# A change to a kernel

A Trainium2 kernel in Tile for eight cores. Each change is traced through the code before it is run; then its result is given, and at the end why.

## The reference

~~~python
import jax, jax.numpy as jnp
from jax import lax
import numpy as np
D_MODEL = 1024
BATCH = 1
SEQ = 256
DEPTH = 2
PL_DIM = 256
EPS = 1e-6
A_WIDTH = 512
A_GROUPS = 8
CONV_W = 3
SB_HEADS = 8
SB_HEAD_DIM = 64
SB_WIDTH = SB_HEADS * SB_HEAD_DIM
Q_BLOCK = 128
IN_EVEN = 3 * A_WIDTH + 3 * SB_WIDTH
MIX_EVEN = A_WIDTH + SB_WIDTH
C_WIDTH = 2048
C_GROUPS = 8
C_GROUP_DIM = C_WIDTH // C_GROUPS
CHUNK = 128
N_GROUPS = 4
EXP_PER_GROUP = 8
N_EXPERTS = N_GROUPS * EXP_PER_GROUP
TOP_K = 2
D_EXPERT = 256
N_EVEN = (DEPTH + 1) // 2
N_ODD = DEPTH // 2
kernel_name = "hybrid_conv_stickbreak_gmlp_hmoe"
def rmsnorm(x, g):
    xf = x.astype(jnp.float32)
    y = xf * lax.rsqrt(jnp.mean(xf * xf, axis=-1, keepdims=True) + EPS)
    return (y * g.astype(jnp.float32)).astype(x.dtype)
def short_conv_mixer(h, gb, gc, conv_w):
    z = gc * h
    kern = conv_w[:, None, :].astype(z.dtype)
    y = lax.conv_general_dilated(z, kern, window_strides=(1,), padding=[(CONV_W - 1, 0)],
                                 dimension_numbers=('NWC', 'WIO', 'NWC'),
                                 feature_group_count=A_WIDTH)
    return gb * y
def stick_breaking_attention(q, k, v):
    S = q.shape[1]
    scale = SB_HEAD_DIM ** -0.5
    outs = []
    for blk in range(S // Q_BLOCK):
        t0 = blk * Q_BLOCK
        L = t0 + Q_BLOCK
        z = jnp.einsum('bqhd,bkhd->bhqk', q[:, t0:L], k[:, :L],
                       preferred_element_type=jnp.float32) * scale
        t_idx = t0 + jnp.arange(Q_BLOCK)[:, None]
        s_idx = jnp.arange(L)[None, :]
        mask = s_idx < t_idx
        log_beta = jax.nn.log_sigmoid(z)
        log_rem = jnp.where(mask, jax.nn.log_sigmoid(-z), 0.0)
        later = lax.cumsum(log_rem, axis=3, reverse=True) - log_rem
        a = jnp.where(mask, jnp.exp(log_beta + later), 0.0)
        outs.append(jnp.einsum('bhqk,bkhd->bqhd', a.astype(v.dtype), v[:, :L]))
    return jnp.concatenate(outs, axis=1)
def even_mixer(xn, w_in, conv_w, w_out):
    B, S, _ = xn.shape
    proj = xn @ w_in
    cuts = [A_WIDTH, 2 * A_WIDTH, 3 * A_WIDTH, 3 * A_WIDTH + SB_WIDTH, 3 * A_WIDTH + 2 * SB_WIDTH]
    h, gb, gc, q, k, v = jnp.split(proj, cuts, axis=-1)
    y_a = short_conv_mixer(h, gb, gc, conv_w)
    shp = (B, S, SB_HEADS, SB_HEAD_DIM)
    y_b = stick_breaking_attention(q.reshape(shp), k.reshape(shp), v.reshape(shp))
    y = jnp.concatenate([y_a, y_b.reshape(B, S, SB_WIDTH)], axis=-1)
    return y @ w_out
def odd_mixer(xn, w_in, g_v, w_s, b_s, w_out):
    B, S, _ = xn.shape
    zc = jax.nn.gelu(xn @ w_in)
    u, v = jnp.split(zc, 2, axis=-1)
    v = rmsnorm(v, g_v)
    n_chunks = S // CHUNK
    v = v.reshape(B, n_chunks, CHUNK, C_GROUPS, C_GROUP_DIM)
    causal = jnp.tril(jnp.ones((CHUNK, CHUNK), dtype=w_s.dtype))
    w_m = w_s * causal
    gate = jnp.einsum('gts,bcsgd->bctgd', w_m, v) + b_s.T[None, None, :, :, None]
    y = u * gate.reshape(B, S, C_WIDTH)
    return y @ w_out
def hier_moe(xn, wc, bc, wf, bf, w1, w3, w2):
    B, S, D = xn.shape
    T = B * S
    xt = xn.reshape(T, D)
    pc = jax.nn.softmax((xt @ wc + bc).astype(jnp.float32), axis=-1)
    pg, gi = lax.top_k(pc, 1)
    lf = (xt @ wf + bf).astype(jnp.float32).reshape(T, N_GROUPS, EXP_PER_GROUP)
    idx = jnp.broadcast_to(gi[:, :, None], (T, 1, EXP_PER_GROUP))
    lf_sel = jnp.take_along_axis(lf, idx, axis=1)[:, 0]
    pf = jax.nn.softmax(lf_sel, axis=-1)
    wtop, ei = lax.top_k(pf, TOP_K)
    wtop = wtop / jnp.sum(wtop, axis=-1, keepdims=True)
    gates = pg * wtop
    eid = gi * EXP_PER_GROUP + ei
    comb = jnp.sum(jax.nn.one_hot(eid, N_EXPERTS, dtype=jnp.float32) * gates[..., None], axis=1)
    comb = comb.astype(xt.dtype)
    y = jnp.zeros_like(xt)
    for e in range(N_EXPERTS):
        he = jax.nn.silu(xt @ w1[e]) * (xt @ w3[e])
        y = y + comb[:, e:e + 1] * (he @ w2[e])
    return y.reshape(B, S, D)
def _nrm(k, shape, scale):
    return jax.random.normal(k, shape, jnp.float32) * scale
def _gain(k, shape):
    return 1.0 + 0.02 * jax.random.normal(k, shape, jnp.float32)
def setup_float32(seed: int = 0) -> dict:
    key = jax.random.key(0)
    ks = jax.random.split(key, 24)
    D = D_MODEL
    return {
        "x": _nrm(ks[0], (BATCH, SEQ, D), 1.0),
        "p": _nrm(ks[1], (DEPTH, BATCH, SEQ, PL_DIM), 1.0),
        "norm_mix": _gain(ks[2], (DEPTH, D)),
        "norm_ffn": _gain(ks[3], (DEPTH, D)),
        "norm_pl": _gain(ks[4], (DEPTH, D)),
        "final_norm": _gain(ks[5], (D,)),
        "w_in_even": _nrm(ks[6], (N_EVEN, D, IN_EVEN), D ** -0.5),
        "conv_w_even": _nrm(ks[7], (N_EVEN, CONV_W, A_WIDTH), CONV_W ** -0.5),
        "w_out_even": _nrm(ks[8], (N_EVEN, MIX_EVEN, D), MIX_EVEN ** -0.5),
        "w_in_odd": _nrm(ks[9], (N_ODD, D, 2 * C_WIDTH), D ** -0.5),
        "g_v_odd": _gain(ks[10], (N_ODD, C_WIDTH)),
        "w_s_odd": _nrm(ks[11], (N_ODD, C_GROUPS, CHUNK, CHUNK), CHUNK ** -0.5),
        "b_s_odd": 1.0 + _nrm(ks[12], (N_ODD, C_GROUPS, CHUNK), 0.02),
        "w_out_odd": _nrm(ks[13], (N_ODD, C_WIDTH, D), C_WIDTH ** -0.5),
        "router_c": _nrm(ks[14], (DEPTH, D, N_GROUPS), D ** -0.5),
        "router_c_b": _nrm(ks[15], (DEPTH, N_GROUPS), 0.01),
        "router_f": _nrm(ks[16], (DEPTH, D, N_EXPERTS), D ** -0.5),
        "router_f_b": _nrm(ks[17], (DEPTH, N_EXPERTS), 0.01),
        "moe_w1": _nrm(ks[18], (DEPTH, N_EXPERTS, D, D_EXPERT), D ** -0.5),
        "moe_w3": _nrm(ks[19], (DEPTH, N_EXPERTS, D, D_EXPERT), D ** -0.5),
        "moe_w2": _nrm(ks[20], (DEPTH, N_EXPERTS, D_EXPERT, D), D_EXPERT ** -0.5),
        "w_pe": _nrm(ks[21], (DEPTH, PL_DIM, D), PL_DIM ** -0.5),
        "w_pg": _nrm(ks[22], (DEPTH, D, D), D ** -0.5),
    }
def reference_float32(x, p, norm_mix, norm_ffn, norm_pl, final_norm,
              w_in_even, conv_w_even, w_out_even,
              w_in_odd, g_v_odd, w_s_odd, b_s_odd, w_out_odd,
              router_c, router_c_b, router_f, router_f_b,
              moe_w1, moe_w3, moe_w2, w_pe, w_pg):
    h = x
    for i in range(DEPTH):
        j = i // 2
        xn = rmsnorm(h, norm_mix[i])
        if i % 2 == 0:
            h = h + even_mixer(xn, w_in_even[j], conv_w_even[j], w_out_even[j])
        else:
            h = h + odd_mixer(xn, w_in_odd[j], g_v_odd[j], w_s_odd[j], b_s_odd[j], w_out_odd[j])
        xn = rmsnorm(h, norm_ffn[i])
        h = h + hier_moe(xn, router_c[i], router_c_b[i], router_f[i], router_f_b[i],
                         moe_w1[i], moe_w3[i], moe_w2[i])
        gate = jax.nn.sigmoid(rmsnorm(h, norm_pl[i]) @ w_pg[i])
        h = h + gate * (p[i] @ w_pe[i])
    return rmsnorm(h, final_norm)
_drawn_inputs = setup_float32
def setup_float32(seed=0):
    import zlib
    import numpy as np
    out = dict(_drawn_inputs(seed))
    spreads = {}
    factors = {'norm_pl': 34.405,
     'final_norm': 7.271,
     'g_v_odd': 25.588,
     'b_s_odd': 17.959,
     'router_c_b': 24.66,
     'router_f_b': 3.669}
    for name, (base, spread) in spreads.items():
        noise = np.random.default_rng([zlib.crc32(name.encode()), seed]).standard_normal(out[name].shape)
        drawn = base * np.exp(spread * noise) if base else spread * noise
        out[name] = __import__('jax').numpy.asarray(drawn.astype(out[name].dtype))
    for name, factor in factors.items():
        out[name] = (out[name] * factor).astype(out[name].dtype)
    return out
def setup_inputs():
    return {k: jnp.asarray(v).astype(jnp.bfloat16) for k, v in setup_float32(0).items()}
def reference(**inputs):
    out = reference_float32(**{k: v.astype(jnp.float32) for k, v in inputs.items()})
    return jax.tree.map(lambda v: v.astype(jnp.bfloat16), out)
~~~

## The kernel

This version passes the check below. Parts that the changes do not touch are left out, as marked.

~~~python
from concourse import mybir, bass
A3 = ("core_a", "core_b", "hbm")
BF = mybir.dt.bfloat16
F32 = mybir.dt.float32
I32 = mybir.dt.int32
ALU = mybir.AluOpType
ACT = mybir.ActivationFunctionType
AX = mybir.AxisListType.X
ENG = mybir.EngineType
GROUPS = [list(range(8))]
EPS = 1e-6
C = 64
def input_shard_spec():
    return {
        "w_out_odd": (None, A3, None),
        "w_s_odd": (None, A3, None, None),
        "b_s_odd": (None, A3, None),
        "g_v_odd": (None, A3),
        "norm_pl": (None, A3),
        "moe_w1": (None, A3, None, None),
        "moe_w3": (None, A3, None, None),
        "moe_w2": (None, A3, None, None),
# ... lines 23 to 26 left out
def kernel(tc, ins, outs):
# ... lines 28 to 30 left out
    with tc.sbuf_pool(name="W", bufs=1) as W, tc.psum_pool(name="P", bufs=7) as PS, \
            tc.psum_pool(name="PW", bufs=1) as PW, tc.manual_schedule(engines=order):
        def sb(name, shape, dt=BF, tag=None):
            return W.tile(shape, dt, name=name, tag=tag or name)
        def psum(shape, dt=F32):
            return PS.tile(shape, dt, name="ps", tag="ps")
        def sums(name, h=2, c=1.0):
            t = sb(name, [128, 9, h], F32)
            dve.memset(t[:, 8:9], EPS * c)
            return t
        class Loads:
            depth = 5
            def __init__(self):
                self.issued, self.waits = [], []
            def after(self, instr):
                self.waits.append(instr.ins)
            def dma_start(self, out, in_):
                d = nc.sync.dma_start(out, in_)
                if len(self.issued) >= self.depth:
                    self.waits.append(self.issued[-self.depth].ins)
                for w in self.waits:
                    tc.add_manual_dep(d.ins, w.name,
                                      mybir.DependencyInfo(mybir.DependencyClass.Sync, mybir.DependencyReason.DATA))
                self.waits = []
                self.issued.append(d)
        sy = Loads()
        x_sb = sb("x_sb", [128, 2, 1024], tag="wpg")
        xv = ins["x"][0].rearrange("(a p) d -> p a d", p=128)
        sy.dma_start(x_sb[:, 0], xv[:, 0])
        act.dma_start(x_sb[:, 1], xv[:, 1])
        rpa = sb("rpa", [32, 128])
        act.dma_start(rpa[0:16, :], ins["norm_mix"][:, :].rearrange("l (k c) -> (l k) c", c=128))
        act.dma_start(rpa[16:32, :], ins["norm_ffn"][:, :].rearrange("l (k c) -> (l k) c", c=128))
        act.preload_act_table_set("natural_log_exp_and_others")
        idle = sb("idle", [128, 512])
        dve.memset(idle[:], 0.0)
        def const(name, fill, *steps, n=128):
            t = sb(name, [128, n], F32 if name == "onesf" else BF)
            pool.memset(t[:], fill)
            for op, sign, value in steps:
                pool.affine_select(out=t[:], in_=t[:], compare_op=op, fill=value, base=0,
                                   pattern=[[sign, n]], channel_multiplier=-sign)
            return t[:]
        ident = const("ident", 0.0, (ALU.not_equal, 1, 1.0))
        pid = nc.sync.partition_id()
        vpid = dve.partition_id()
        wine = sb("wine", [128, 8, 6, 64])
        wv = ins["w_in_even"][0].rearrange("(k p) (b c) -> p k b c", p=128, b=6)
# ... lines 79 to 82 left out
        sy.depth = 7
# ... lines 84 to 96 left out
        iota_ = sb("iota", [128, 4 * C])
        pool.iota(iota_[:], pattern=[[1, 4 * C]], base=-256, channel_multiplier=0, allow_small_or_imprecise_dtypes=True)
        iota = iota_[:]
        mhalf = sb("mhalf", [128, 2], F32)
        pool.memset(mhalf[:], -0.5)
        zc = sb("zc", [64, 258], F32)
        pool.memset(zc[:, 0:2], 0.0)
        wrf = sb("wrf", [128, 2, 8, 36])
        rb = sb("rb", [128, 2, 36])
        def load_router(q, l):
            first = q.dma_start(wrf[:, l, :, 0:4], ins["router_c"][l].rearrange("(k p) c -> p k c", p=128))
            q.dma_start(wrf[:, l, :, 4:36], ins["router_f"][l].rearrange("(k p) c -> p k c", p=128))
            return first
        tc.add_manual_dep(load_router(pool, 0).ins, sy.issued[2].ins.name,
                          mybir.DependencyInfo(mybir.DependencyClass.Sync, mybir.DependencyReason.DATA))
        pool.dma_start(rpn[0:2, :], ins["norm_pl"][:, :])
        pool.dma_start(rb[:, :, 0:4], ins["router_c_b"][:, :].partition_broadcast(128))
        pool.dma_start(rb[:, :, 4:36], ins["router_f_b"][:, :].partition_broadcast(128))
        mtri = const("mtri", 1.0, (ALU.is_ge, 1, 0.0))
        wpe = sb("wpe", [128, 2, 2, 128])
        p_sb = sb("p_sb", [128, 2, 2, 256])
        def load_pe(l):
            sy.dma_start(wpe[:, l], ins["w_pe"][l].rearrange("(k p) c -> p k c", p=128))
            sy.dma_start(p_sb[:, l], ins["p"][l, 0].rearrange("(a p) c -> p a c", p=128))
        w1 = sb("w1", [128, 4, 8, 256])
        w3 = sb("w3", [128, 4, 8, 256])
        w2 = sb("w2", [128, 4, 2, 1024])
        def moe_loads(l):
            todo = []
            def load(t, v, parts):
                n = 4 // parts
                for k in range(0, 4, n):
                    sy.dma_start(t[:, k:k + n], v[:, k:k + n])
# ... lines 130 to 134 left out
            for h in range(2):
                for e in range(4):
                    v = ins["moe_w2"][l, e].rearrange("(k p) f -> p k f", p=128)
                    hs = slice(h * 512, (h + 1) * 512)
                    def load2(parts, t=w2[:, e, :, hs], v=v[:, :, hs]):
                        n = 2 // parts
                        for k in range(0, 2, n):
                            sy.dma_start(t[:, k:k + n], v[:, k:k + n])
                    todo.append(load2)
            return todo
        def run(todo, n, parts=1):
            for _ in range(min(n, len(todo))):
                todo.pop(0)(parts)
        todo0 = moe_loads(0)
# ... lines 149 to 151 left out
        hsc = [sb(f"hsc{l}", [128, 8, 2, 128]) for l in range(2)]
# ... lines 153 to 167 left out
        pwarm = PW.tile([128, 512], F32, name="pwarm")
        def warm(src, n):
            for _ in range(n):
                pe.matmul(pwarm[:, 0:src.free_size()], lhsT=idle[:, 0:128], rhs=src, start=True, stop=True)
        def evict(i, out, in_):
            if i % 2 == 0:
                return dve.tensor_copy(out, in_)
            return act.copy(out, in_)
        half = lambda a: slice(a * 128, (a + 1) * 128)
        A2A = "R p S f -> S p R f"
        AG = "R p f -> S p R f"
        def exchanges():
            return tc.collective(replica_groups=GROUPS, shared_outs=shared, sems=32)
        with exchanges() as first_cc:
            at = [first_cc, iter(first_cc.sems)]
            def send(dst, src, pat, kind="repeat"):
                cc, sem = at[0], next(at[1])
                inc = cc.remote_dma_broadcast_einops(dst, src, remote_sem=sem, **{kind: pat})
                return lambda: cc.wait_inc(sem, inc, acquire=[dst])
            def gather_cols(dst, src):
                return send(dst[:, 0:8], src, AG)
            def table(name):
                act.preload_act_table_set(name)
# ... lines 191 to 220 left out
            def proj(t, p0, c0, m):
                for k in range(8):
                    pe.matmul(t[p0:p0 + m, :], lhsT=wf[:, k, c0:c0 + m], rhs=xT[:, k], start=k == 0, stop=k == 7)
# ... lines 224 to 252 left out
            x_own = sb("x_own", [128, 2, 128])
            gmix1 = sb("gmix1", [128, 1], F32)
            cols = sb("cols", [128, 16], F32)
            coln = sb("coln", [128, 16], F32)
# ... lines 257 to 277 left out
            for a in range(2):
                dve.tensor_scalar(v_sb[:, a], pv[:, a], r0[:, a:a + 1], None, ALU.mult)
            pe.matmul(z[1][:], lhsT=uinc, rhs=sp[1][:], start=False, stop=True, skip_group_check=True)
            pe.matmul(z[0][:], lhsT=uinc, rhs=sp[0][:], start=False, stop=False, skip_group_check=True)
            pe.matmul(z[0][:, 128:256], lhsT=negones, rhs=sp[1][:], start=False, stop=True, skip_group_check=True)
            aT = [sb("aT0", [128, 256]), sb("aT1", [128, 128])]
            act.activation(aT[1][:], z[1][:], ACT.Exp)
            act.activation(aT[0][:], z[0][:], ACT.Exp)
            dve.scalar_tensor_tensor(yc[:], zc[:, 2:258], convw[2], yc[:], ALU.mult, ALU.add)
            dve.tensor_tensor(gb[:], pgb[:], rbc[0:64, :], ALU.mult)
            dve.tensor_tensor(ysend[0:64, :], yc[:], gb[:], ALU.mult)
            py = psum([128, 256])
            pe.matmul(py[64:128, :], lhsT=v_sb[:, 0], rhs=aT[0][:], start=True, stop=False)
            pe.matmul(py[64:128, 128:256], lhsT=v_sb[:, 1], rhs=aT[1][:], start=False, stop=True)
            act.copy(ysend[64:128, :], py[64:128, :])
            dve.tensor_copy(x_own[:], x_sb[:, :, bass.ds(vpid * 128, 128)])
            dve.tensor_copy(gmix1[:], colsa[:, bass.ds(vpid + 8, 1)])
            x_ownT = sb("x_ownT", [128, 2, 128])
            wro = [sb(f"wro{l}", [128, 36]) for l in range(2)]
            def scale_router(l):
                pool.tensor_tensor(wrf[:, l], wrf[:, l], gffn[l].unsqueeze(2).to_broadcast([128, 8, 36]), ALU.mult)
            scale_router(0)
            def gate_prep(l):
                pT = sb(f"pT{l}", [128, 2, 256], tag="pT")
                for k in range(2):
                    t = psum([128, 256], BF)
                    for a in range(2):
                        pe.transpose(t[:, half(a)], p_sb[:, l, a, half(k)], ident)
                    dve.tensor_copy(pT[:, k], t[:])
                t = psum([128, 2, 128])
                for a in range(2):
                    for k in range(2):
                        pe.matmul(t[:, a], lhsT=pT[:, k, half(a)], rhs=wpe[:, l, k], start=k == 0, stop=k == 1)
                peh = sb(f"peh{l}", [128, 2, 128], F32, tag=f"peh{l}")
                dve.tensor_scalar(peh[:], t[:], 0.5, None, ALU.mult)
                return peh
            wpg = sb("wpg", [128, 2, 8, 128])
            def load_gate(l):
                v = ins["w_pg"][l].rearrange("(k p) c -> p k c", p=128)
                for k in range(0, 8, 4):
                    sy.dma_start(wpg[:, l, k:k + 4], v[:, k:k + 4])
            wino = sb("wino", [128, 8, 2, 256])
            wiv = ins["w_in_odd"][0].rearrange("(k p) (b c) -> p k b c", p=128, b=2)
            def load_wino(b):
                for k in range(0, 8, 4):
                    sy.dma_start(wino[:, k:k + 4, b], wiv[:, k:k + 4, b, bass.ds(pid * 256, 256)])
            ws = sb("ws", [128, 128])
            gvb = sb("gvb", [128, 256])
            bs = sb("bs", [1, 2, 128])
            woo = sb("woo", [128, 2, 1024])
            def load_mixer1(todo):
                sy.dma_start(ws[:], ins["w_s_odd"][0, 0])
                run(todo, 1)
                sy.dma_start(gvb[:], ins["g_v_odd"][:, :].partition_broadcast(128).rearrange("p a b -> p (a b)"))
                run(todo, 1)
                for m in range(2):
                    sy.dma_start(bs[:, m], ins["b_s_odd"][0])
            def load_woo():
                for k in range(2):
                    sy.dma_start(woo[:, k], ins["w_out_odd"][0].rearrange("(k p) c -> p k c", p=128)[:, k])
            gfb = sb("gfb", [128, 128])
            def routing(l, Lr, mean, got_h):
# ... lines 340 to 344 left out
                for a in range(2):
                    dve.scalar_tensor_tensor(lg[:, a], Lr[:, a, 0:36], r[:, a:a + 1], rb[:, l], ALU.mult, ALU.add)
                gm = sb(f"gm{l}", [128, 2], F32)
                dve.tensor_reduce(gm[:], lg[:, :, 0:4], AX, ALU.max)
# ... lines 349 to 395 left out
            def above(l, m32, mx):
                k32 = sb(f"k32{l}", [128, 2, 32])
                dve.tensor_tensor(k32[:], m32[:], mx[:, :, 1:2].to_broadcast([128, 2, 32]), ALU.is_ge)
                return k32
            def count_max(l, k32):
                pc = psum([1, 32])
                for a in range(2):
                    pe.matmul(pc[:], lhsT=ones[:, 0:1], rhs=k32[:, a], start=a == 0, stop=a == 1)
                dve.tensor_reduce(cmax[:, l:l + 1], pc[:], AX, ALU.max)
                if l == 1:
                    cm = sb("cm", [1, 1], F32)
                    dve.tensor_reduce(cm[:], cmax[:], AX, ALU.max)
                    dve.tensor_scalar(flag[:], cm[:], float(C), None, ALU.is_gt)
            def experts(l, tag, i0, r, pos, mid, hs, gate=None):
                E = sb("E" + tag, [128, 2, 4, C], tag="E")
                io = iota[:, i0:i0 + C].unsqueeze(1).to_broadcast([128, 4, C])
                for a in range(2):
                    dve.tensor_tensor(E[:, a], io, pos[:, a].unsqueeze(2).to_broadcast([128, 4, C]), ALU.is_equal)
                if mid:
                    gate = mid[0]()
                xg = sb("xg" + tag, [128, 8, 4, C], tag="xg")
                for j in range(8):
                    t = psum([128, 4 * C])
                    for a in range(2):
                        pe.matmul(t[:], lhsT=hs[:, j, a], rhs=E[:, a].rearrange("p e c -> p (e c)"), start=a == 0, stop=a == 1)
                    o, g = xg[:, j].rearrange("p e c -> p (e c)"), gffn[l][:, j:j + 1]
                    if j % 2 == 0:
                        dve.tensor_scalar(o, t[:], g, None, ALU.mult)
                    else:
                        act.mul(o, t[:], g)
                GT = sb("GT" + tag, [128, 2, 256], tag="GT")
                gcol = sb("gcol" + tag, [128, 2], F32, tag="gcol")
                he = sb("he" + tag, [128, 4, 2, C], tag="he")
                ye = sb("ye" + tag, [128, 2, 1024], tag="ye")
                def up(e):
                    t = psum([128, 4, C])
                    for m in range(4):
                        wt = (w1, w3)[m // 2]
                        for k in range(8):
                            pe.matmul(t[:, m], lhsT=wt[:, e, k, half(m % 2)], rhs=xg[:, k, e], start=k == 0, stop=k == 7)
                    th = sb(f"th{e}" + tag, [128, 2, C], F32, tag=f"th{e}")
                    act.activation(th[:], t[:, 0:2], ACT.Silu)
                    dve.tensor_tensor(he[:, e], th[:], t[:, 2:4], ALU.mult)
                def down(q, h):
                    t2 = psum([128, 512])
                    for k in range(2):
                        for i in range(2):
                            e = 2 * q + i
                            pe.matmul(t2[i * C:(i + 1) * C, :], lhsT=he[:, e, k], rhs=w2[:, e, k, h * 512:(h + 1) * 512],
                                      start=k == 0, stop=k == 1)
                    evict(q, ye[:, q, h * 512:(h + 1) * 512], t2[:])
# ... lines 447 to 462 left out
                up(3)
                if mid:
                    mid[1]()
                for h in range(2):
                    for q in range(2):
                        down(q, h)
                for a in range(2):
                    for j0 in (0, 4):
                        t = psum([128, 4, 128])
                        for j in range(4):
                            for q in range(2):
                                pe.matmul(t[:, j], lhsT=ye[:, q, half(j0 + j)], rhs=GT[:, q, half(a)], start=q == 0, stop=q == 1)
                        yield a, j0, t
                if mid:
                    mid[2]()
            def moe(l, rt, passes, first, ahead=lambda: None):
                r, pos, sel, m32, mx, e4, e5 = rt
                snd = [sb(f"snd{l}{a}", [128, 8, 128], tag=f"snd{a}") for a in range(2)]
                got = []
                box = {}
                def mid():
                    box["gate"] = gates(l, sel, e4, e5)
                    if first:
                        box["k32"] = above(l, m32, mx)
                    return box["gate"]
                def count():
                    if first:
                        count_max(l, box["k32"])
                for n in range(passes):
                    for a, j0, t in experts(l, f"{l}", n * C, r, pos, None if n else (mid, ahead, count), hsc[l], box.get("gate")):
                        o = snd[a][:, j0:j0 + 4]
                        if n == 0:
                            sent.append(evict(j0 // 4, o, t[:]))
                        else:
                            dve.tensor_tensor(o, t[:], o, ALU.add)
                        if n == passes - 1 and j0 == 4:
                            got.append(send(land[l][a][:], snd[a][:], A2A, "rearrange"))
                return got
            def recip_rms(sall, h, name):
                s_ = sb(name + "s", [128, h], F32)
                dve.tensor_reduce(s_[:], sall[:].rearrange("p r a -> p a r"), AX, ALU.add)
                r = sb(name, [128, h], F32)
                pool.tensor_tensor(r[:], s_[:], mhalf[:, 0:h], ALU.pow)
                return r
            def gate_stage(l, hs, got, peh, done, first, todo=()):
                got2, gots, tok, rh, sq = [], [], [], [], []
                for a in range(2):
                    got[a]()
                    t = psum([128, 128])
                    pe.matmul(t[:], lhsT=hs[:, a], rhs=ident, start=True, stop=False)
                    for q in range(8):
                        pe.matmul(t[:], lhsT=ident, rhs=land[l][a][:, q], start=False, stop=q == 7)
                    h2 = sb(f"h2{l}{a}", [128, 128], tag=f"h2{a}")
                    h2_ = dve.tensor_scalar(h2[:], t[:], gpl[l], None, ALU.mult)
                    if a == 0:
                        got2.append(send(h2all[l][a][:], h2[:], AG))
                    sq.append(sb(f"sq{l}{a}", [128, 128], tag=f"sq{a}"))
                    act.activation(sq[a][:], t[:], ACT.Square, scale=1.0 / 16)
                if l == 0 and first:
                    sy.after(h2_)
                    load_woo()
                    run(todo, 1)
                ps2 = psum([128, 2])
                for a in range(2):
                    pe.matmul(ps2[:, a:a + 1], lhsT=sq[a][:], rhs=ones[:, 0:1], start=True, stop=True)
                    s2 = sb(f"s2{l}{a}", [128, 1], F32)
                    dve.tensor_copy(s2[:], ps2[:, a:a + 1])
                    gots.append(gather_cols(s2all[l][a], s2[:]))
                    if a == 0:
                        got2.append(send(h2all[l][1][:], h2[:], AG))
                    t = psum([128, 128])
                    pe.matmul(t[:], lhsT=ident, rhs=hs[:, a], start=True, stop=False)
                    for q in range(8):
                        pe.matmul(t[:], lhsT=land[l][a][:, q], rhs=ident, start=False, stop=q == 7)
                    tok.append(t)
                zt = [psum([128, 128]) for a in range(2)]
                th = [sb(f"gth{l}{a}", [128, 128], F32, tag=f"gth{a}") for a in range(2)]
                h3t = [sb(f"h3t{l}{a}", [128, 128]) for a in range(2)]
                for a in range(2):
                    gots[a]()
                    rh.append(recip_rms(s2all[l][a], 1, f"r2{l}{a}"))
                for a in range(2):
                    got2[a]()
                    for k in range(8):
                        pe.matmul(zt[a][:], lhsT=h2all[l][a][:, k], rhs=wpg[:, l, k], start=k == 0, stop=k == 7)
                    if l == 0 and a == 0:
                        warm(idle[:, 0:256], 4)
                    act.activation(th[a][:], zt[a][:], ACT.Tanh, scale=rh[a][:])
                for a in range(2):
                    gp = sb(f"gp{l}{a}", [128, 128], F32, tag=f"gp{a}")
                    dve.scalar_tensor_tensor(gp[:], th[a][:], 1.0, peh[:, a], ALU.add, ALU.mult)
                    dve.tensor_tensor(h3t[a][:], gp[:], tok[a][:], ALU.add)
                    done(a, h3t[a])
            def mean_sq(src, out, name, n):
                j = sb("j" + name, [128, src.free_size()], F32)
                return dve.scalar_tensor_tensor(j[:], src, 1.0 / n, src, ALU.mult, ALU.mult, accum_out=out)
            peh, sent = [], []
            def mixer_out(l, w, y, n, res, resT, fills, sending, sent_all):
                sndm = [sb(f"sndm{l}{a}", [128, 8, 128], tag=f"sndm{a}") for a in range(2)]
                gm_ = []
                for a in range(2):
                    for j0 in (0, 4):
                        t = psum([128, 4, 128])
                        for j in range(4):
                            for m in range(n):
                                pe.matmul(t[:, j], lhsT=w(m, j0 + j), rhs=y(m, a), start=m == 0, stop=m == n - 1)
                        sent.append(evict(j0 // 4, sndm[a][:, j0:j0 + 4], t[:]))
                    gm_.append(send(landm[l][a][:], sndm[a][:], A2A, "rearrange"))
                sy.depth = 4
                sy.after(sent[-1])
                sending(0)
                pl = psum([128, 2, 36])
                for a in range(2):
                    for j in range(8):
                        pe.matmul(pl[:, a], lhsT=sndm[a][:, j], rhs=wrf[:, l, j], start=j == 0, stop=False)
                    pe.matmul(pl[:, a], lhsT=resT(a), rhs=wro[l][:], start=False, stop=True)
                ls = sb(f"ls{l}", [128, 2, 36], F32)
                sy.after(dve.tensor_copy(ls[:], pl[:]))
                sending(1)
                gl = send(lall[l][:], ls[:], "R p a f -> S p R a f")
                s1 = sb(f"s1{l}", [128, 2], F32)
                jq = sb(f"jq{l}", [128, 2, 128], F32, tag="jq")
                hs = sb(f"hs{l}", [128, 2, 128])
                ph = [psum([128, 128]) for a in range(2)]
                warm(idle[:, 0:256], fills[0])
                for a in range(2):
                    pe.matmul(ph[a][:], lhsT=ident, rhs=res(a), start=True, stop=False)
                for a in range(2):
                    gm_[a]()
                    for q in range(8):
                        pe.matmul(ph[a][:], lhsT=landm[l][a][:, q], rhs=ident, start=False, stop=q == 7)
                    if l == 1 and a == 0:
                        table("natural_log_exp_and_others")
                    act.activation(jq[:, a], ph[a][:], ACT.Square, scale=1.0 / 32, accum_out=s1[:, a:a + 1])
                    if a == 0:
                        dve.tensor_copy(hs[:, a], ph[a][:])
                g1 = gather_cols(s1all[l], s1[:])
                L = sb(f"L{l}", [128, 2, 36], F32)
                sent.append(act.copy(hs[:, 1], ph[1][:]))
                sy.after(sent[-1])
                sent_all()
                gh = send(hall[l][:], hs[:], "R p a f -> S p R a f")
                warm(idle[:, 0:256], fills[1])
                gl()
                dve.tensor_reduce(L[:], lall[l][:].rearrange("p r a c -> p a c r"), AX, ALU.add)
                g1()
                m1 = sb(f"m1{l}", [128, 2], F32)
                dve.tensor_reduce(m1[:], s1all[l][:].rearrange("p r a -> p a r"), AX, ALU.add)
                rt = routing(l, L, m1[:], gh)
                warm(idle[:, 0:256], fills[2])
                return hs, rt
            pt = psum([128, 2, 128], BF)
            for a in range(2):
                pe.transpose(pt[:, a], x_own[:, a], ident)
            ptn = psum([128, 16], BF)
            pe.transpose(ptn[:], rpn[:], ident[0:16, 0:16])
            def early():
                dve.tensor_copy(x_ownT[:], pt[:])
                dve.tensor_copy(wro[0][:], wrf[:, 0, bass.ds(vpid, 1)].rearrange("p k c -> p (k c)"))
                dve.tensor_copy(coln[:], ptn[:])
            hs0, rt0 = mixer_out(0, lambda m, j: woe[:, half(j)], lambda m, a: ysend[:, half(a)], 1,
                                 lambda a: x_own[:, a], lambda a: x_ownT[:, a], (6, 25, 8), lambda i: (early(), run(todo0, 1, 2)) if i == 0 else run(todo0, 2, 2), lambda: run(todo0, 24))
            wm = sb("wm", [128, 128])
            cmax = sb("cmax", [1, 2], F32)
            flag = sb("flag", [1, 1], I32)
            def tail(passes, first):
                if not first:
                    run(moe_loads(0), 24)
                todo = moe_loads(1)
                if first:
                    load_pe(0)
                    load_gate(0)
                    load_wino(1)
                got = moe(0, rt0, passes, first)
                table("gelu_apprx_tanh_and_others")
                if first:
                    peh.append(gate_prep(0))
                    sy.after(sent[-1])
                    load_wino(0)
                warm(idle[:, 0:256], 4)
                got3, got3s, h3T, h3 = [], [], [], []
                def next_layer(a, h3t):
                    h3.append(h3t)
                    pt = psum([128, 128], BF)
                    pe.transpose(pt[:], h3t[:], ident)
                    h3s = sb(f"h3s{a}", [128, 128])
                    sent.append(dve.tensor_scalar(h3s[:], pt[:], gmix1[:], None, ALU.mult))
                    got3.append(send(h3all[a][:], h3s[:], AG))
                    s3 = sb(f"s3{a}", [128, 1], F32)
                    j = sb(f"j3{a}", [128, 128], F32)
                    act.activation(j[:], h3t[:], ACT.Square, scale=1.0 / 32, accum_out=s3[:])
                    got3s.append(gather_cols(s3all[0][a], s3[:]))
                    t = sb(f"h3T{a}", [128, 128])
                    act.copy(t[:], pt[:])
                    h3T.append(t)
                gate_stage(0, hs0, got, peh[0], next_layer, first, todo)
                sy.after(sent[-1])
                if first:
                    load_mixer1(todo)
                    load_router(sy, 1)
                    sy.depth = 5
                    run(todo, 6, 2)
                vg = sb("vg", [128, 2, 256])
                ssv = [sb(f"ssv{a}", [128, 1], F32) for a in range(2)]
                gv = []
                vsc = sb("vsc", [128, 2, 256])
                warm(idle[:, 0:256], 6)
                r3, dg = [], []
                def scales(a):
                    got3s[a]()
                    r3.append(recip_rms(s3all[0][a], 1, f"r3{a}"))
                def diag(a):
                    d = sb(f"dg{a}", [128, 128], F32)
                    dve.tensor_scalar(d[:], ident, r3[a][:], None, ALU.mult)
                    dg.append(d)
                def vpart(a):
                    got3[a]()
                    t = psum([128, 256])
                    for k in range(8):
                        pe.matmul(t[:], lhsT=h3all[a][:, k], rhs=wino[:, k, 1], start=k == 0, stop=k == 7)
                    act.activation(vg[:, a], t[:], ACT.Gelu_apprx_tanh, scale=r3[a][:])
                def vsums(a):
                    d = mean_sq(vg[:, a], ssv[a][:], f"v{a}", 2048)
                    gv.append(gather_cols(svall[a], ssv[a][:]))
                    return d
# ... lines 688 to 690 left out
                def spread(a):
                    t = psum([128, 128])
                    pe.matmul(t[:], lhsT=onesf, rhs=dg[a][:], start=True, stop=True)
                    act.copy(r3s[:, a], t[:])
                def umm(a):
                    t = psum([128, 2, 128])
                    for m in range(2):
                        for k in range(8):
                            pe.matmul(t[:, m], lhsT=wino[:, k, 0, half(m)], rhs=h3all[a][:, k], start=k == 0, stop=k == 7)
                    return t
                def upart(a, t):
                    dve.tensor_tensor(us[:, a], t[:], r3s[:, a].unsqueeze(1).to_broadcast([128, 2, 128]), ALU.mult)
                    act.activation(uT[:, a], us[:, a], ACT.Gelu_apprx_tanh)
                wmr = sb("wmr", [128, 2, 128])
                yT = sb("yT", [128, 2, 2, 128])
                pgt = {}
                def gated(a):
                    dve.tensor_scalar(wmr[:, a], wm[:], rv[a][:], None, ALU.mult)
                    for m in range(2):
                        pe.matmul(pgt[a][:, m], lhsT=vsc[:, a, half(m)], rhs=wmr[:, a], start=False, stop=True,
                                  skip_group_check=True)
                def biases(a):
                    pgt[a] = psum([128, 2, 128])
                    pe.matmul(pgt[a][:], lhsT=ones[0:1, :], rhs=bs[:],
                              start=True, stop=False, skip_group_check=True)
                def yout(a):
                    dve.tensor_tensor(yT[:, a], pgt[a][:], uT[:, a], ALU.mult)
                rv = []
# ... lines 719 to 733 left out
                spread(1)
                if first:
                    tw = psum([128, 128], BF)
                    pe.transpose(tw[:], ws[:], ident)
# ... lines 738 to 742 left out
                u1 = umm(1)
                if first:
                    scale_router(1)
                gated(0)
                yout(0)
                upart(1, u1)
                gated(1)
                yout(1)
                if first:
                    dve.tensor_copy(wro[1][:], wrf[:, 1, bass.ds(vpid, 1)].rearrange("p k c -> p (k c)"))
                hs1, rt = mixer_out(1, lambda m, j: woo[:, m, half(j)], lambda m, a: yT[:, a, m], 2,
                                    lambda a: h3[a][:], lambda a: h3T[a][:], (6, 25, 8), lambda i: run(todo, i, 2), lambda: run(todo, 24))
                if first:
                    load_pe(1)
                    load_gate(1)
                    sy.dma_start(gfb[:], ins["final_norm"][:].partition_broadcast(128))
                got = moe(1, rt, passes, first)
                if first:
                    peh.append(gate_prep(1))
                warm(idle[:, 0:256], 4)
                gf, gs = [], []
                def finish(a, h3t):
                    s3 = sb(f"s4{a}", [128, 1], F32)
                    j = sb(f"j4{a}", [128, 128], F32)
                    act.activation(j[:], h3t[:], ACT.Square, scale=1.0 / 32, accum_out=s3[:])
                    gs.append(gather_cols(s3all[1][a], s3[:]))
                    fo = sb(f"fo{a}", [128, 128])
                    dve.tensor_tensor(fo[:], h3t[:], gfb[:], ALU.mult)
                    gf.append(send(fall[a][:], fo[:], AG))
                gate_stage(1, hs1, got, peh[1], finish, first)
                ov = outs[0][0].rearrange("(a p) d -> p a d", p=128)
                rf = []
                for a in range(2):
                    gs[a]()
                    rf.append(recip_rms(s3all[1][a], 1, f"rf{a}"))
                for a in range(2):
                    gf[a]()
                    o = sb(f"o{a}", [128, 1024], tag=f"sndm{a}")
                    fv = fall[a][:].rearrange("p r f -> p (r f)")
                    dve.tensor_scalar(o[:, 0:832], fv[:, 0:832], rf[a][:], None, ALU.mult)
                    act.mul(o[:, 832:1024], fv[:, 832:1024], rf[a][:])
                    sy.dma_start(ov[:, a], o[:])
# ... lines 785 to 792 left out
~~~

## The check

Each version is built for the chip and then run in the instruction-level simulator with its race detector on. The run must end, and the outputs must be finite and agree with the reference within bounds. A version can fail by a data race, a semaphore race, a deadlock, NaN or inf, wrong values, a read of memory that it has not written, or a refusal by the build. The simulator fills memory that was never written with NaN and refuses most reads of bytes that still belong to an earlier tile. Tile gives a tile its slot at its first write; tiles of one tag take their slots in the order in which the code first writes them, while other ready work may be reordered; a deadlock over slots is found when the kernel is built. The race detector takes semaphore waits and drains, with what follows from them, as order. Queue order serves between TensorE's matmuls and transposes, except in the row-tile case below; on another engine it does not order a compute instruction's write after an earlier compute instruction's read, whatever the distance. It also counts as data races, when nothing orders them, two engines on one PSUM bank and 32-partition quadrant, reads included; two matmuls from different row tiles of one tiling mode into one bank and quadrant; and two Pool instructions in which different Q7 cores both read or both write the same 16 partitions, the cores being counted from each operand's start partition. A wait on an engine's compute instruction covers its earlier compute instructions. Most reads of SBUF or PSUM bytes last written under another tensor's name are refused, padding included.

## Change 1, to the kernel above

~~~diff
--- before.py
+++ after.py
@@ -61,6 +61,9 @@
         rpa = sb("rpa", [32, 128])
         act.dma_start(rpa[0:16, :], ins["norm_mix"][:, :].rearrange("l (k c) -> (l k) c", c=128))
         act.dma_start(rpa[16:32, :], ins["norm_ffn"][:, :].rearrange("l (k c) -> (l k) c", c=128))
+        rb = sb("rb", [128, 2, 36])
+        act.dma_start(rb[:, :, 0:4], ins["router_c_b"][:, :].partition_broadcast(128))
+        act.dma_start(rb[:, :, 4:36], ins["router_f_b"][:, :].partition_broadcast(128))
         act.preload_act_table_set("natural_log_exp_and_others")
         idle = sb("idle", [128, 512])
         dve.memset(idle[:], 0.0)
@@ -102,7 +105,6 @@
         zc = sb("zc", [64, 258], F32)
         pool.memset(zc[:, 0:2], 0.0)
         wrf = sb("wrf", [128, 2, 8, 36])
-        rb = sb("rb", [128, 2, 36])
         def load_router(q, l):
             first = q.dma_start(wrf[:, l, :, 0:4], ins["router_c"][l].rearrange("(k p) c -> p k c", p=128))
             q.dma_start(wrf[:, l, :, 4:36], ins["router_f"][l].rearrange("(k p) c -> p k c", p=128))
@@ -110,8 +112,9 @@
         tc.add_manual_dep(load_router(pool, 0).ins, sy.issued[2].ins.name,
                           mybir.DependencyInfo(mybir.DependencyClass.Sync, mybir.DependencyReason.DATA))
         pool.dma_start(rpn[0:2, :], ins["norm_pl"][:, :])
-        pool.dma_start(rb[:, :, 0:4], ins["router_c_b"][:, :].partition_broadcast(128))
-        pool.dma_start(rb[:, :, 4:36], ins["router_f_b"][:, :].partition_broadcast(128))
+        bs = sb("bs", [1, 2, 128])
+        for m in range(2):
+            pool.dma_start(bs[:, m], ins["b_s_odd"][0])
         mtri = const("mtri", 1.0, (ALU.is_ge, 1, 0.0))
         wpe = sb("wpe", [128, 2, 2, 128])
         p_sb = sb("p_sb", [128, 2, 2, 256])
@@ -287,8 +290,10 @@
             dve.tensor_tensor(gb[:], pgb[:], rbc[0:64, :], ALU.mult)
             dve.tensor_tensor(ysend[0:64, :], yc[:], gb[:], ALU.mult)
             py = psum([128, 256])
+            warm(idle[:, 0:256], 4)
             pe.matmul(py[64:128, :], lhsT=v_sb[:, 0], rhs=aT[0][:], start=True, stop=False)
             pe.matmul(py[64:128, 128:256], lhsT=v_sb[:, 1], rhs=aT[1][:], start=False, stop=True)
+            warm(idle[:, 0:256], 5)
             act.copy(ysend[64:128, :], py[64:128, :])
             dve.tensor_copy(x_own[:], x_sb[:, :, bass.ds(vpid * 128, 128)])
             dve.tensor_copy(gmix1[:], colsa[:, bass.ds(vpid + 8, 1)])
@@ -319,19 +324,17 @@
             wino = sb("wino", [128, 8, 2, 256])
             wiv = ins["w_in_odd"][0].rearrange("(k p) (b c) -> p k b c", p=128, b=2)
             def load_wino(b):
-                for k in range(0, 8, 4):
-                    sy.dma_start(wino[:, k:k + 4, b], wiv[:, k:k + 4, b, bass.ds(pid * 256, 256)])
+                n = 4 - 2 * b
+                for k in range(0, 8, n):
+                    sy.dma_start(wino[:, k:k + n, b], wiv[:, k:k + n, b, bass.ds(pid * 256, 256)])
             ws = sb("ws", [128, 128])
             gvb = sb("gvb", [128, 256])
-            bs = sb("bs", [1, 2, 128])
             woo = sb("woo", [128, 2, 1024])
             def load_mixer1(todo):
                 sy.dma_start(ws[:], ins["w_s_odd"][0, 0])
                 run(todo, 1)
                 sy.dma_start(gvb[:], ins["g_v_odd"][:, :].partition_broadcast(128).rearrange("p a b -> p (a b)"))
                 run(todo, 1)
-                for m in range(2):
-                    sy.dma_start(bs[:, m], ins["b_s_odd"][0])
             def load_woo():
                 for k in range(2):
                     sy.dma_start(woo[:, k], ins["w_out_odd"][0].rearrange("(k p) c -> p k c", p=128)[:, k])
@@ -419,7 +422,7 @@
                     for a in range(2):
                         pe.matmul(t[:], lhsT=hs[:, j, a], rhs=E[:, a].rearrange("p e c -> p (e c)"), start=a == 0, stop=a == 1)
                     o, g = xg[:, j].rearrange("p e c -> p (e c)"), gffn[l][:, j:j + 1]
-                    if j % 2 == 0:
+                    if j in (0, 1, 2, 4, 6):
                         dve.tensor_scalar(o, t[:], g, None, ALU.mult)
                     else:
                         act.mul(o, t[:], g)
@@ -429,10 +432,11 @@
                 ye = sb("ye" + tag, [128, 2, 1024], tag="ye")
                 def up(e):
                     t = psum([128, 4, C])
-                    for m in range(4):
-                        wt = (w1, w3)[m // 2]
-                        for k in range(8):
-                            pe.matmul(t[:, m], lhsT=wt[:, e, k, half(m % 2)], rhs=xg[:, k, e], start=k == 0, stop=k == 7)
+                    for k in range(8):
+                        for m in range(4):
+                            wt = (w1, w3)[m // 2]
+                            pe.matmul(t[:, m], lhsT=wt[:, e, k, half(m % 2)], rhs=xg[:, k, e], start=k == 0, stop=k == 7,
+                                      skip_group_check=True)
                     th = sb(f"th{e}" + tag, [128, 2, C], F32, tag=f"th{e}")
                     act.activation(th[:], t[:, 0:2], ACT.Silu)
                     dve.tensor_tensor(he[:, e], th[:], t[:, 2:4], ALU.mult)
@@ -473,8 +477,6 @@
                             for q in range(2):
                                 pe.matmul(t[:, j], lhsT=ye[:, q, half(j0 + j)], rhs=GT[:, q, half(a)], start=q == 0, stop=q == 1)
                         yield a, j0, t
-                if mid:
-                    mid[2]()
             def moe(l, rt, passes, first, ahead=lambda: None):
                 r, pos, sel, m32, mx, e4, e5 = rt
                 snd = [sb(f"snd{l}{a}", [128, 8, 128], tag=f"snd{a}") for a in range(2)]
@@ -489,7 +491,7 @@
                     if first:
                         count_max(l, box["k32"])
                 for n in range(passes):
-                    for a, j0, t in experts(l, f"{l}", n * C, r, pos, None if n else (mid, ahead, count), hsc[l], box.get("gate")):
+                    for a, j0, t in experts(l, f"{l}", n * C, r, pos, None if n else (mid, ahead), hsc[l], box.get("gate")):
                         o = snd[a][:, j0:j0 + 4]
                         if n == 0:
                             sent.append(evict(j0 // 4, o, t[:]))
@@ -497,14 +499,14 @@
                             dve.tensor_tensor(o, t[:], o, ALU.add)
                         if n == passes - 1 and j0 == 4:
                             got.append(send(land[l][a][:], snd[a][:], A2A, "rearrange"))
-                return got
+                return got, count
             def recip_rms(sall, h, name):
                 s_ = sb(name + "s", [128, h], F32)
                 dve.tensor_reduce(s_[:], sall[:].rearrange("p r a -> p a r"), AX, ALU.add)
                 r = sb(name, [128, h], F32)
                 pool.tensor_tensor(r[:], s_[:], mhalf[:, 0:h], ALU.pow)
                 return r
-            def gate_stage(l, hs, got, peh, done, first, todo=()):
+            def gate_stage(l, hs, got, peh, count, done, first, todo=()):
                 got2, gots, tok, rh, sq = [], [], [], [], []
                 for a in range(2):
                     got[a]()
@@ -513,20 +515,16 @@
                     for q in range(8):
                         pe.matmul(t[:], lhsT=ident, rhs=land[l][a][:, q], start=False, stop=q == 7)
                     h2 = sb(f"h2{l}{a}", [128, 128], tag=f"h2{a}")
-                    h2_ = dve.tensor_scalar(h2[:], t[:], gpl[l], None, ALU.mult)
+                    dve.tensor_scalar(h2[:], t[:], gpl[l], None, ALU.mult)
                     if a == 0:
                         got2.append(send(h2all[l][a][:], h2[:], AG))
                     sq.append(sb(f"sq{l}{a}", [128, 128], tag=f"sq{a}"))
                     act.activation(sq[a][:], t[:], ACT.Square, scale=1.0 / 16)
-                if l == 0 and first:
-                    sy.after(h2_)
-                    load_woo()
-                    run(todo, 1)
                 ps2 = psum([128, 2])
                 for a in range(2):
                     pe.matmul(ps2[:, a:a + 1], lhsT=sq[a][:], rhs=ones[:, 0:1], start=True, stop=True)
                     s2 = sb(f"s2{l}{a}", [128, 1], F32)
-                    dve.tensor_copy(s2[:], ps2[:, a:a + 1])
+                    s2_ = dve.tensor_copy(s2[:], ps2[:, a:a + 1])
                     gots.append(gather_cols(s2all[l][a], s2[:]))
                     if a == 0:
                         got2.append(send(h2all[l][1][:], h2[:], AG))
@@ -535,6 +533,11 @@
                     for q in range(8):
                         pe.matmul(t[:], lhsT=land[l][a][:, q], rhs=ident, start=False, stop=q == 7)
                     tok.append(t)
+                count()
+                if l == 0 and first:
+                    sy.after(s2_)
+                    load_woo()
+                    run(todo, 1)
                 zt = [psum([128, 128]) for a in range(2)]
                 th = [sb(f"gth{l}{a}", [128, 128], F32, tag=f"gth{a}") for a in range(2)]
                 h3t = [sb(f"h3t{l}{a}", [128, 128]) for a in range(2)]
@@ -557,11 +560,13 @@
                 j = sb("j" + name, [128, src.free_size()], F32)
                 return dve.scalar_tensor_tensor(j[:], src, 1.0 / n, src, ALU.mult, ALU.mult, accum_out=out)
             peh, sent = [], []
-            def mixer_out(l, w, y, n, res, resT, fills, sending, sent_all):
+            def mixer_out(l, w, y, n, res, resT, fills, sending, sent_all, between=None):
                 sndm = [sb(f"sndm{l}{a}", [128, 8, 128], tag=f"sndm{a}") for a in range(2)]
                 gm_ = []
                 for a in range(2):
                     for j0 in (0, 4):
+                        if (a, j0) == (0, 4) and between:
+                            between()
                         t = psum([128, 4, 128])
                         for j in range(4):
                             for m in range(n):
@@ -619,9 +624,9 @@
             def early():
                 dve.tensor_copy(x_ownT[:], pt[:])
                 dve.tensor_copy(wro[0][:], wrf[:, 0, bass.ds(vpid, 1)].rearrange("p k c -> p (k c)"))
-                dve.tensor_copy(coln[:], ptn[:])
+            early()
             hs0, rt0 = mixer_out(0, lambda m, j: woe[:, half(j)], lambda m, a: ysend[:, half(a)], 1,
-                                 lambda a: x_own[:, a], lambda a: x_ownT[:, a], (6, 25, 8), lambda i: (early(), run(todo0, 1, 2)) if i == 0 else run(todo0, 2, 2), lambda: run(todo0, 24))
+                                 lambda a: x_own[:, a], lambda a: x_ownT[:, a], (6, 25, 8), lambda i: (dve.tensor_copy(coln[:], ptn[:]), run(todo0, 1, 2)) if i == 0 else run(todo0, 2, 2), lambda: run(todo0, 24))
             wm = sb("wm", [128, 128])
             cmax = sb("cmax", [1, 2], F32)
             flag = sb("flag", [1, 1], I32)
@@ -633,13 +638,12 @@
                     load_pe(0)
                     load_gate(0)
                     load_wino(1)
-                got = moe(0, rt0, passes, first)
+                got, count = moe(0, rt0, passes, first)
                 table("gelu_apprx_tanh_and_others")
                 if first:
                     peh.append(gate_prep(0))
                     sy.after(sent[-1])
                     load_wino(0)
-                warm(idle[:, 0:256], 4)
                 got3, got3s, h3T, h3 = [], [], [], []
                 def next_layer(a, h3t):
                     h3.append(h3t)
@@ -655,7 +659,7 @@
                     t = sb(f"h3T{a}", [128, 128])
                     act.copy(t[:], pt[:])
                     h3T.append(t)
-                gate_stage(0, hs0, got, peh[0], next_layer, first, todo)
+                gate_stage(0, hs0, got, peh[0], count, next_layer, first, todo)
                 sy.after(sent[-1])
                 if first:
                     load_mixer1(todo)
@@ -744,22 +748,23 @@
                 if first:
                     scale_router(1)
                 gated(0)
+                warm(idle[:, 0:256], 5)
                 yout(0)
                 upart(1, u1)
-                gated(1)
-                yout(1)
-                if first:
-                    dve.tensor_copy(wro[1][:], wrf[:, 1, bass.ds(vpid, 1)].rearrange("p k c -> p (k c)"))
+                def second():
+                    gated(1)
+                    yout(1)
+                    if first:
+                        dve.tensor_copy(wro[1][:], wrf[:, 1, bass.ds(vpid, 1)].rearrange("p k c -> p (k c)"))
                 hs1, rt = mixer_out(1, lambda m, j: woo[:, m, half(j)], lambda m, a: yT[:, a, m], 2,
-                                    lambda a: h3[a][:], lambda a: h3T[a][:], (6, 25, 8), lambda i: run(todo, i, 2), lambda: run(todo, 24))
+                                    lambda a: h3[a][:], lambda a: h3T[a][:], (6, 25, 8), lambda i: run(todo, i, 2), lambda: run(todo, 24), second)
                 if first:
                     load_pe(1)
                     load_gate(1)
                     sy.dma_start(gfb[:], ins["final_norm"][:].partition_broadcast(128))
-                got = moe(1, rt, passes, first)
+                got, count = moe(1, rt, passes, first)
                 if first:
                     peh.append(gate_prep(1))
-                warm(idle[:, 0:256], 4)
                 gf, gs = [], []
                 def finish(a, h3t):
                     s3 = sb(f"s4{a}", [128, 1], F32)
@@ -769,7 +774,7 @@
                     fo = sb(f"fo{a}", [128, 128])
                     dve.tensor_tensor(fo[:], h3t[:], gfb[:], ALU.mult)
                     gf.append(send(fall[a][:], fo[:], AG))
-                gate_stage(1, hs1, got, peh[1], finish, first)
+                gate_stage(1, hs1, got, peh[1], count, finish, first)
                 ov = outs[0][0].rearrange("(a p) d -> p a d", p=128)
                 rf = []
                 for a in range(2):
~~~

### Trace

**Step 1. Hunks in order.**
- `rb` tile and its two loads move from the Pool queue to the ACT queue, near the start.
- `bs` tile and its two loads move from `load_mixer1` (SP) to the Pool queue.
- `warm(idle[:, 0:256], 4)` and `warm(..., 5)` are added around the `py` matmuls. They write `pwarm` in pool PW.
- `load_wino(b)`: the chunk is `n = 4 - 2 * b`.
- `experts`: xg column j=2 moves from ACT to DVE.
- `up(e)`: loops are swapped to k outer, m inner, with `skip_group_check=True`. It touches one `ps` bank.
- `mid[2]()` goes. `count` is returned by `moe` and called in `gate_stage`, taking one `ps` slot for `pc`.
- `load_woo` now waits on `s2_` instead of `h2_`.
- `mixer_out` gains `between`. `early()` is called before it, and the `coln` copy stays inside `sending(0)`.
- Two `warm(..., 4)` calls go and one `warm(..., 5)` is added. `second()` wraps `gated(1)`, `yout(1)` and the `wro[1]` copy.

**Step 2. `rb` and `bs`.** `rb[:, :, 0:4]` and `rb[:, :, 4:36]` together cover all 36 columns under the same name before the read `rb[:, l]` in `routing`. The two loads do not overlap. `bs[:, m]` for m=0,1 is [1,128] each, and the source `ins["b_s_odd"][0]` is [1,128] under its group shard. `biases` reads `bs[:]` later, and Tile tracks that read against the loads. The loads are plain copies, legal from either queue. `sy.issued` gets two fewer entries, but the only printed fixed index, `sy.issued[2]`, refers to an entry made earlier.

**Step 3. `load_wino`.** For b=0, n=4: k=0,4. For b=1, n=2: k=0,2,4,6. Slices `k:k + n` cover 0..8 without overlap. `depth` chains each load to an earlier one in the list, so no wait points forward.

**Step 4. Warm matmuls beside `py`.** Can they disturb `py`? `pwarm` is [128,512] F32, a 2 KiB bank of its own in PW. `py` is opened with `start=True` on [64:128, 0:256], and the second matmul adds on columns 128:256. The warm matmuls clear only the bits of `pwarm`'s bank. `idle` was zeroed by `dve.memset`. Two TensorE writes to `pwarm` are in queue order, and both use all rows.

**Step 5. xg split.** j=2 now uses `dve.tensor_scalar(o, t[:], g, ...)` with one PSUM input and a per-partition F32 column, the form already used for j=0.

**Step 6. `up(e)`.** `t = psum([128, 4, C])` holds 4*64*4 = 1024 bytes per partition, so all four m share one bank. Each `t[:, m]` is 64 columns on partitions 0..127, thus all four quadrants. The order is now:
- k=0, m=0, start=True: clears the bank's bits, writes columns 0..63, sets their bits.
- k=0, m=1, start=True: clears the bank's bits again, including columns 0..63, then writes 64..127.
- k=0, m=2, start=True: clears again, leaving bits only on 128..191.
- k=0, m=3, start=True: clears again, leaving bits only on 192..255.
- k=1, m=0, start=False: bits of 0..63 are clear. Does it add?

The Trainium skill's PSUM page says that one `first_mm` clears the whole 2 KiB bank on each quadrant written, and that a matmul without it overwrites where the bit is clear. So k=1 replaces the k=0 product for m=0, and likewise for m=1 and m=2. For m=3 the bit is set, so k=1 adds.
- k=2..7: bits are set everywhere, and all four add.

At the end m=0,1,2 hold the sum over k=1..7 and m=3 the sum over k=0..7. The old order ran each m to k=7 before the next `start=True`, so the later clear hit only finished groups, whose data stays. `skip_group_check=True` only takes away the group check and changes no flag.

**Step 7. Is some other use in the kernel a contrast?** `down(q, h)` also interleaves two groups (i=0,1) with `start=k == 0`, but their outputs are `t2[0:64]` and `t2[64:128]`, which are different quadrants. `biases` opens the whole bank once with `start=True`, and `gated` adds with `start=False`. Neither pattern covers four column groups on the same quadrants, so nothing closes step 6.

**Step 8. Size of the error.** D_MODEL is 1024 and each k covers 128 rows. Both halves of the w1 product and the first half of the w3 product lose one eighth of their contraction. The relative error on those is about sqrt(1/8), 35 percent. Every expert, token and layer is affected. The result passes through `ACT.Silu` and the product, then into h. `norm_pl` is scaled by 34, so the sigmoid gate sees the shift strongly, and layer 1's top-k routing can flip. The values stay finite: every column was written at k=0 and again later, so no NaN is read.

**Step 9. `count` moved.** `box["k32"]` is set in `mid` at n=0, before `moe` returns, and `k32{l}` has its own tag. `cmax` and `flag` are declared before `tail` is called. In `gate_stage`, `tok[0]` and `tok[1]` are live when `pc` takes a slot. `ps2` has been read by the two `s2` copies and `pc` is read by `count_max` itself, so seven slots suffice. With `first` false, `count` does nothing. The reader of `flag` is left out of print, but it follows the first tail, whose `gate_stage(1, ...)` has already called `count`.

**Step 10. `early`, `second` and removed waits.** `early()` reads `pt` and `wrf[:, 0]` after `scale_router(0)`. `ptn` stays live through the four `t` tiles of `mixer_out` and is then copied. `second()` runs before the (0,4) tile, and `yT[:, 1]` and `wro[1]` are written there ahead of their readers at a=1 and in `pl`. `y(m, 0)` needs only `yT[:, 0]`, written by `yout(0)`. `pgt[1]` was opened by `biases`, and its one bank plus `t` fits. Replacing `sy.after(h2_)` by `sy.after(s2_)` delays `load_woo` without dropping the tracked write order.

**Step 11. Forecast.** No build refusal, race or slot cycle is found in the printed lines. The certain fault is step 6: three of four accumulation groups lose their k=0 term on every schedule, silently. Finite but wrong values are expected at the comparison.

Verdict before the run: it gives wrong values (chance of passing: 4 in 100).

### Result

The version gave wrong values.

~~~text
AssertionError: relative error 1.229250e-01 > 2e-2
assert 0.12292500471906295 < 0.02
~~~

## Trying a fix

Step 6 found this fault. The relative error 1.229250e-01 against the bound 2e-2 fits its lost k=0 terms for m=0,1,2 in `up(e)`. A repair that keeps k outermost must clear the bank's bits once, before any of its four groups holds a sum.

~~~diff
--- before.py
+++ after.py
@@ -436,5 +436,5 @@
                         for m in range(4):
                             wt = (w1, w3)[m // 2]
-                            pe.matmul(t[:, m], lhsT=wt[:, e, k, half(m % 2)], rhs=xg[:, k, e], start=k == 0, stop=k == 7,
+                            pe.matmul(t[:, m], lhsT=wt[:, e, k, half(m % 2)], rhs=xg[:, k, e], start=k == 0 and m == 0, stop=k == 7,
                                       skip_group_check=True)
                     th = sb(f"th{e}" + tag, [128, 2, C], F32, tag=f"th{e}")
~~~

Only k=0, m=0 now clears the bits, on all four quadrants. The k=0 products for m=1,2,3 find clear bits and overwrite; each later k finds set bits and adds, so all four groups hold eight terms. No tile or PSUM slot is added. The main risk is a dependency or memory rule against opening columns with start=False. It looks small. Chance of passing: 88 in 100.

The patched version passed the check.

The run confirms that one bit-clearing matmul per bank suffices in the simulator; the patched version was not run on a chip. The patch cures the fault, adds no order and gives up nothing: k stays outermost and the rest of the change stands. Its dependency on the single opening matmul is now a condition: k=0, m=0 has to come first. `down` needs no such edit, and the passing run proves no untouched hunk on its own. Clearing once is not the only possible repair, although the text before the run says that a repair must do so: on trn2 a VectorE memset of the region to 0.0, with no `start=True` on any of its matmuls, also gives the right sums.

## Why change 1 failed

The rule is the one in the Trainium skill's page on PSUM: a starting matmul clears the written-bits, not the data, of its whole 2 KiB bank on the quadrants it writes, and a later non-starting matmul overwrites where the bit is clear. Before the change, m outermost protected these lines: each group had its last term before the next start cleared bits. A chip is harmed too, silently, since the rule is measured on trn2.

The trace in hindsight. The forecast before the first run was right. Step 6 decided it, by running k=0 and k=1 over the four groups, and its counts hold. Step 7 rightly set apart `down`, whose row halves lie in different quadrants.

Steps 1 and 5 are wrong on one point: the column that moves from ACT to DVE is j=1, while j=2 was on DVE already under `j % 2 == 0`. The form used is the same, so this does not touch the fault.

Step 8's estimate of about 35 percent concerns the three partial products, not the output, where the run gave 12.3 percent; routing flips are not shown by the run. Step 9 rested on the reader of `flag`, which is left out, and its slot count was asserted, not listed. Step 10 likewise took the place of the `biases` calls from lines that are left out. The patched version keeps the moved loads, `count`, `second`, the warm matmuls and the k-outer loop, and it passes as a whole, so the doubts of steps 2 to 5, 9 and 10 show no fault in the simulator.

To carry over. When a change interleaves accumulation groups that sit in different columns of one PSUM bank on the same quadrants, check whether one group's `start=True` falls between any two matmuls of another group.
